# A change to a kernel

A Trainium2 kernel in Tile. Each change is traced through the code before it is run; then its result is given, and at the end why.

## The inputs

From the reference program:

~~~python
D_MODEL = 1024
BATCH = 1
SEQ = 2048
DEPTH = 2
N_MIXERS = 2
N_ATTN_LAYERS = (DEPTH + 1) // 2
N_POOL_LAYERS = DEPTH // 2
N_HEADS = 16
QK_NOPE_DIM = 64
QK_ROPE_DIM = 32
V_HEAD_DIM = 64
Q_LORA_RANK = 256
KV_LORA_RANK = 128
ROPE_THETA = 10000.0
Q_BLOCK = 128
POOL_WINDOWS = (2, 4, 8, 16)
N_POOL_GROUPS = 4
POOL_GROUP_DIM = D_MODEL // N_POOL_GROUPS
N_EXPERT_GROUPS = 8
EXPERTS_PER_GROUP = 8
N_EXPERTS = N_EXPERT_GROUPS * EXPERTS_PER_GROUP
TOP_K_IN_GROUP = 2
D_EXPERT = 256
EXPERT_BLOCK = 128
DEEPNORM_ALPHA = (2 * DEPTH) ** 0.25
DEEPNORM_BETA = (8 * DEPTH) ** -0.25
LN_EPS = 1e-5
RMS_EPS = 1e-6
kernel_name = 'mla_pool_hier_moe_deepnorm'
_drawn_inputs = setup_inputs
def setup_inputs(seed: int = 0) -> dict:
    key = jax.random.key(seed)
    ks = jax.random.split(key, 24)
    f32 = jnp.float32
    nrm = lambda k, shape, s: jax.random.normal(k, shape, f32) * s
    LAT = Q_LORA_RANK + KV_LORA_RANK + QK_ROPE_DIM
    return {
        'x': jax.random.normal(ks[0], (BATCH, SEQ, D_MODEL), f32),
        'positions': (jnp.arange(SEQ, dtype=jnp.int32)[None, :]
                      + jax.random.randint(ks[1], (BATCH, 1), 0, 4096, dtype=jnp.int32)),
        'ln_g': 1.0 + nrm(ks[2], (DEPTH, 2, D_MODEL), 0.02),
        'ln_b': nrm(ks[3], (DEPTH, 2, D_MODEL), 0.02),
        'mla_w_in': nrm(ks[4], (N_ATTN_LAYERS, D_MODEL, LAT), D_MODEL ** -0.5),
        'mla_q_norm': 1.0 + nrm(ks[5], (N_ATTN_LAYERS, Q_LORA_RANK), 0.02),
        'mla_w_uq': nrm(ks[6], (N_ATTN_LAYERS, Q_LORA_RANK, N_HEADS * (QK_NOPE_DIM + QK_ROPE_DIM)), Q_LORA_RANK ** -0.5),
        'mla_kv_norm': 1.0 + nrm(ks[7], (N_ATTN_LAYERS, KV_LORA_RANK), 0.02),
        'mla_w_ukv': nrm(ks[8], (N_ATTN_LAYERS, KV_LORA_RANK, N_HEADS * (QK_NOPE_DIM + V_HEAD_DIM)), KV_LORA_RANK ** -0.5),
        'mla_w_o': nrm(ks[9], (N_ATTN_LAYERS, N_HEADS * V_HEAD_DIM, D_MODEL), (N_HEADS * V_HEAD_DIM) ** -0.5 * DEEPNORM_BETA),
        'pool_w': nrm(ks[10], (N_POOL_LAYERS, N_POOL_GROUPS, POOL_GROUP_DIM, POOL_GROUP_DIM), POOL_GROUP_DIM ** -0.5 * DEEPNORM_BETA),
        'pool_b': nrm(ks[11], (N_POOL_LAYERS, D_MODEL), 0.02),
        'pool_scale': 1.0 + nrm(ks[12], (N_POOL_LAYERS, D_MODEL), 0.1),
        'moe_w_grp': nrm(ks[13], (DEPTH, D_MODEL, N_EXPERT_GROUPS), D_MODEL ** -0.5),
        'moe_b_grp': nrm(ks[14], (DEPTH, N_EXPERT_GROUPS), 0.01),
        'moe_w_exp': nrm(ks[15], (DEPTH, D_MODEL, N_EXPERTS), D_MODEL ** -0.5),
        'moe_b_exp': nrm(ks[16], (DEPTH, N_EXPERTS), 0.01),
        'moe_w1': nrm(ks[17], (DEPTH, N_EXPERTS, D_MODEL, D_EXPERT), D_MODEL ** -0.5),
        'moe_w3': nrm(ks[18], (DEPTH, N_EXPERTS, D_MODEL, D_EXPERT), D_MODEL ** -0.5),
        'moe_w2': nrm(ks[19], (DEPTH, N_EXPERTS, D_EXPERT, D_MODEL), D_EXPERT ** -0.5 * DEEPNORM_BETA),
    }
def setup_inputs(seed=0):
    import zlib
    import numpy as np
    out = dict(_drawn_inputs(seed))
    spreads = {}
    factors = {'mla_q_norm': 8.0,
     'mla_kv_norm': 8.0,
     'pool_b': 3.723,
     'moe_b_grp': 7.327,
     'moe_b_exp': 26.989}
    for name, (base, spread) in spreads.items():
        noise = np.random.default_rng([zlib.crc32(name.encode()), seed]).standard_normal(out[name].shape)
        drawn = base * np.exp(spread * noise) if base else spread * noise
        out[name] = __import__('jax').numpy.asarray(drawn.astype(out[name].dtype))
    for name, factor in factors.items():
        out[name] = (out[name] * factor).astype(out[name].dtype)
    return out
~~~

## The kernel

This version passes the check below. Parts that the changes do not touch are left out, as marked.

~~~python
import math
from contextlib import ExitStack
import numpy as np
import concourse.bass as bass
import concourse.tile as tile
from concourse import mybir
F32 = mybir.dt.float32
F32R = mybir.dt.float32r
BF16 = mybir.dt.bfloat16
I32 = mybir.dt.int32
U32 = mybir.dt.uint32
AF = mybir.ActivationFunctionType
ALU = mybir.AluOpType
AX = mybir.AxisListType
PSUM = bass.MemoryType.PSUM
DRAM = bass.MemoryType.DRAM
P = 128
S = 2048
D = 1024
NT = S // P
ND = D // P
# ... lines 22 to 42 left out
F = 256
NF = F // P
# ... lines 45 to 49 left out
QL = 256
# ... lines 51 to 53 left out
TB = 512
# ... lines 55 to 58 left out
LN_EPS = 1e-5
ALPHA = 4 ** 0.25
TWO_PI = 2 * math.pi
PI_LO = 3.1415925
def groups():
# ... lines 64 to 66 left out
    line = [(p, q) for p in range(AT3, AT2) for q in range(3)]
    threes = [line[i:i + NQ] for i in range(0, len(line), NQ)]
    line = [(p, q) for p in range(AT2 + AT4, NE) for q in range(2)]
# ... lines 70 to 77 left out
    work = mid.pop(0)
    for i in range(len(big)):
        for part in (small, big, mid if i % 3 == 1 else []):
            if part:
                work = work + part.pop(0)
# ... lines 83 to 85 left out
GROUPS, WORK = groups()
G = len(GROUPS)
LINE = list(dict.fromkeys(p for g in WORK for p, _ in GROUPS[g]))
ENDS = [max(i for i, g in enumerate(WORK) if any(x == p for x, _ in GROUPS[g])) for p in LINE]
def block_runs():
# ... lines 91 to 98 left out
    for (_, j, q), run in found.items():
        ps, gs = [p for p, _ in run], [g for _, g in run]
# ... lines 101 to 106 left out
def make_consts(tc, pool):
    nc = tc.nc
    c = Consts()
    c.ident = pool.tile([P, P], F32, name="ident")
    nc.gpsimd.memset(c.ident, 1.0)
    nc.gpsimd.affine_select(c.ident, c.ident, pattern=[[-1, P]], compare_op=ALU.is_equal, fill=0.0,
                            base=0, channel_multiplier=1)
# ... lines 114 to 131 left out
    c.half = pool.tile([P, 2], F32, name="half")
# ... lines 133 to 138 left out
def run_slots(starts):
    starts = {k: list(v) for k, v in starts.items()}
    active = []
    slot = min(starts)
    while active or any(k >= slot for k in starts):
        active += starts.pop(slot, [])
        for g in list(active):
            try:
                next(g)
            except StopIteration:
                active.remove(g)
        slot += 1
# ... lines 151 to 161 left out
def rsqrt(nc, pool, v):
    e, n = nc.vector, v.shape[1]
    y = pool.tile([P, n], I32, name="rsq_y", bufs=4)
    e.tensor_scalar(y, v.bitcast(I32), -0.5, 1597463007.0, op0=ALU.mult, op1=ALU.add)
    yf = y.bitcast(F32)
    h = pool.tile([P, n], F32, name="rsq_h", bufs=4)
    e.tensor_scalar(h, v, -0.5, None, op0=ALU.mult)
    t = pool.tile([P, n], F32, name="rsq_t", bufs=4)
    for i in range(3):
        if n == 1:
            e.tensor_scalar(t, yf, yf, h, op0=ALU.mult, op1=ALU.mult)
        else:
            e.tensor_tensor(t, yf, yf, op=ALU.mult)
            e.tensor_tensor(t, t, h, op=ALU.mult)
        e.scalar_tensor_tensor(v if i == 2 else yf, t, 1.5, yf, op0=ALU.add, op1=ALU.mult)
def rope_tables(tc, pool, w, positions, freq, cs):
    nc = tc.nc
    g, v = nc.gpsimd, nc.vector
    cos = pool.tile([P, S], F32, name="cos")
    sin = pool.tile([P, S], F32, name="sin")
    nf = DR // 2
    n = S * nf // P
    def stages():
# ... lines 185 to 215 left out
        for j in range(P // DR):
            rows = slice(j * DR, (j + 1) * DR)
# ... lines 218 to 221 left out
def projections(tc, c, I, QN, QR, K, KR, V, CS, after):
    nc = tc.nc
    with ExitStack() as ctx, ExitStack() as ctxa:
        pa = ctxa.enter_context(tc.tile_pool(name="pj0", bufs=2, reuse_waits="tile"))
        psa = ctxa.enter_context(tc.tile_pool(name="pj_ps0", bufs=2, space=PSUM, reuse_waits="tile"))
        p1 = ctx.enter_context(tc.tile_pool(name="pj1", bufs=1, side="right", reuse_waits="tile"))
        p2 = ctx.enter_context(tc.tile_pool(name="pj2", bufs=2, side="right", reuse_waits="tile"))
        ps = ctx.enter_context(tc.tile_pool(name="pj_ps", bufs=2, side="right", space=PSUM, reuse_waits="tile"))
        xr = {}
        def load_x(t):
            xr[t] = pa.tile([P, ND, 256], F32, name="xr")
            for j in range(2 if t == 0 else 1):
                sl = slice(j * P, (j + 1) * P) if t == 0 else slice(0, 256)
                nc.sync.dma_start(xr[t][:, :, sl], I["xT"][:, t * P:t * P + 256].rearrange("(k p) t -> p k t", p=P)[:, :, sl])
                yield
        def wtiles(pool, shape, nm):
            return [pool.tile(shape, F32R, name=nm + s, bufs=1) for s in "HL"]
        def wsplit(wt, ap, lo_engine=None, width=1024):
            rows = max(1, width // wt[0].shape[2])
            for i in range(0, wt[0].shape[1], rows):
                ks = slice(i, i + rows)
# ... lines 243 to 257 left out
        def latents(t):
            b, tt = divmod(t, TB // P)
            if t % 2 == 0 and t > 0:
                yield from load_x(t)
            yield from wait_stages(4)
# ... lines 263 to 265 left out
            for h in range(2):
                hs = slice(4 * h, 4 * h + 4)
# ... lines 268 to 275 left out
            sq = pa.tile([P, QL], F32, name="sq", bufs=1)
            ss = pa.tile([P, 2], F32, name="ss")
            nc.scalar.activation(sq, pl[:, 0:QL], AF.Square, accum_out=ss[:, 0:1])
            nc.scalar.activation(sq[:, 0:KL], pl[:, QL:QL + KL], AF.Square, accum_out=ss[:, 1:2])
            yield
            rs = pa.tile([P, 2], F32, name="rs")
            for i, n in enumerate((QL, KL)):
                nc.vector.tensor_scalar(rs[:, i:i + 1], ss[:, i:i + 1], 1.0 / n, RMS_EPS, op0=ALU.mult, op1=ALU.add)
            rsqrt(nc, pa, rs)
            yield
            ln = pa.tile([P, LAT], F32, name="ln")
            nc.vector.tensor_scalar(ln[:, QL:QL + KL], pl[:, QL:QL + KL], rs[:, 1:2], None, op0=ALU.mult)
            nc.vector.tensor_copy(ln[:, QL + KL:], pl[:, QL + KL:])
            nc.scalar.activation(ln[:, 0:QL], pl[:, 0:QL], AF.Copy, scale=rs[:, 0:1])
# ... lines 290 to 295 left out
            for i in range(3):
                nc.tensor.transpose(pc[:, i, :], ln[:, i * P:(i + 1) * P], c.ident)
            nc.tensor.transpose(pc[:DR, 3, :], ln[:, QL + KL:], c.ident)
            yield
            sl = slice(tt * P, (tt + 1) * P)
            for i in range(3):
                nc.scalar.activation(cH[:, i, sl], pc[:, i, :], AF.Copy, scale=gq[:, i:i + 1])
            yield
            for i in range(3):
                nc.vector.scalar_tensor_tensor(cL[:, i, sl], pc[:, i, :], gq[:, i:i + 1], cH[:, i, sl].bitcast(F32),
                                               op0=ALU.mult, op1=ALU.subtract)
            nc.vector.tensor_copy(kr[:, sl], pc[:DR, 3, :])
        def proj(b, col, w, ks, c0):
            cH, cL, kr = cc[b]
            pt = ps.tile([P, TB], F32, name="pt", bufs=4)
            n = 0
            cs = slice(col * P, (col + 1) * P)
# ... lines 313 to 331 left out
        def key_rope(b, tb):
            ky = p2.tile([P, TB], F32, name="qy")
            yield from rope(ky[:DR], cc[b][2], DR, tb)
# ... lines 335 to 343 left out
        def query_rope(b, tb, i):
# ... lines 345 to 347 left out
            yield from rope(y, pt, P, tb)
            nc.sync.dma_start(QR[4 * i:4 * i + 4, :, tb].rearrange("h d t -> (h d) t"), y)
        def value(b, tb, tt):
            cH, cL, kr = cc[b]
            v = p2.tile([P, H * DV], F32, name="v")
            sl = slice(tt * P, (tt + 1) * P)
            pvs = []
            for j in range(2):
                pv = ps.tile([P, TB], F32, name="pt", bufs=4)
                pvs.append(pv)
                cs = slice(H * DN + j * TB, H * DN + (j + 1) * TB)
                for n, (a, w) in enumerate(((cH, wkv[0]), (cL, wkv[0]), (cH, wkv[1]))):
                    nc.tensor.matmul(pv, a[:, 2, sl], w[:, 0, cs], start=(n == 0), stop=(n == 2))
# ... lines 361 to 363 left out
            t0 = b * TB + tt * P
            nc.sync.dma_start(V[t0:t0 + P, :], v)
        def jobs(b):
            tb = slice(b * TB, (b + 1) * TB)
# ... lines 368 to 375 left out
        def at(slot, g):
            starts.setdefault(slot, []).append(g)
        at(0, load_x(0))
        at(0, wsplit(win, I["w_in"]))
        for t in range(4):
            at(4 + 4 * t, latents(t))
        at(ROPE_AT, rope_stages)
        at(10, wsplit(wkv, I["w_ukv"], nc.gpsimd))
        at(14, wsplit(wuq, I["w_uq"], nc.gpsimd))
        base = 4 + 4 * 3 + 17
        per = 27
        for b in range(NB):
            for i, j in enumerate(jobs(b)):
                at(base + b * per + i, j)
            if b + 1 < NB:
                for i in range(4):
                    at(base + b * per - 11 + 7 * i, latents(4 * b + 4 + i))
        def behind():
            ctxa.close()
            for i, _ in enumerate(after()):
                if i % 2:
                    yield
        at(base + 3 * per + LATE, behind())
        run_slots(starts)
class Router:
    def __init__(self, tc, c, pool, work, psum, psum1, w_grp, b_grp, w_exp, b_exp, tag):
        nc = tc.nc
        self.tc, self.nc, self.c = tc, nc, c
        self.work, self.psum = work, psum
# ... lines 405 to 412 left out
        self.exp_ = pool.tile([P, NT, 2], F32, name=f"rexp{tag}")
        self.pos = pool.tile([P, NT, 2], F32, name=f"rpos{tag}")
        self.val = pool.tile([P, NT, 2, 2], F32, name=f"rval{tag}")
        for k in range(2):
            nc.gpsimd.tensor_scalar(self.val[:, :, k, 0], c.tok1, 1.0, float(k * S), op0=ALU.mult, op1=ALU.add)
# ... lines 418 to 423 left out
    def tile(self, t, xT):
        nc, c, w = self.nc, self.c, self.work
# ... lines 426 to 443 left out
        nc.scalar.activation(ge, lg[:, 0:NG], AF.Exp, bias=ngm, accum_out=gs)
# ... lines 445 to 449 left out
        nc.vector.tensor_reduce(es, tmp, axis=AX.X, op=ALU.add)
# ... lines 451 to 460 left out
        ps = w.tile([P, 1], F32, name="ps", bufs=4)
        nc.scalar.activation(pe, em[:, 0:2], AF.Exp, bias=nem, accum_out=ps)
        den = w.tile([P, 1], F32, name="den", bufs=4)
        nc.vector.tensor_tensor(den, ps, gs, op=ALU.mult)
# ... lines 465 to 477 left out
        if t in (FIRST_ORDER_AT, ORDER_AT):
            twice = w.tile([P, 2, NE], BF16, name="oh", bufs=4)
            sums = self.ohsum.unsqueeze(1).broadcast_to([P, 2, NE])
            if t == ORDER_AT:
                nc.vector.tensor_tensor(twice, sums, self.mark.unsqueeze(1).broadcast_to([P, 2, NE]), op=ALU.add)
            else:
                nc.vector.tensor_copy(twice, sums)
# ... lines 485 to 487 left out
        for k in range(2):
            nc.vector.scalar_tensor_tensor(rk[:, k], oh[:, k], 1.0, pr, op0=ALU.mult, op1=ALU.mult, accum_out=self.pos[:, t, k:k + 1])
        yield
        for k in range(2):
# ... lines 492 to 496 left out
            nc.tensor.matmul(self.ptab, ov.rearrange("p v e -> p (v e)"), ohp, start=(t == 0 and k == 0),
                             stop=(t == NT - 1 and k == 1))
    def arrange(self, twice, last):
        nc, c, w = self.nc, self.c, self.work
# ... lines 501 to 507 left out
        above = w.tile([P, 2, NE], F32, name="ov", bufs=2)[:, 0]
        nc.vector.tensor_scalar(above, every, mine, None, op0=ALU.is_gt)
        rank = w.tile([P, 1], F32, name="erank", bufs=1)
        nc.vector.tensor_reduce(rank, above, axis=AX.X, op=ALU.add)
        col = rank
        if last:
            col = w.tile([P, 1], F32, name="ecol", bufs=1)
            at = w.tile([P, 1], F32, name="late", bufs=1)
            nc.vector.tensor_scalar(at, rank, NPRE - 0.5, float(AT3 + NPRE), op0=ALU.is_lt, op1=ALU.mult)
            nc.vector.tensor_scalar(col, rank, AT3 + NPRE - 0.5, float(-NPRE), op0=ALU.is_lt, op1=ALU.mult)
            nc.vector.tensor_tensor(col, col, at, op=ALU.add)
            nc.vector.tensor_tensor(col, col, rank, op=ALU.add)
        perm = self.perm if last else w.tile([P, 2, NE], F32, name="ov", bufs=2)
        for v in range(2 if last else 1):
            nc.vector.tensor_scalar(perm[:, v, :], c.iota[:, 0:NE], col, c.half[:, v:v + 1], op0=ALU.is_equal, op1=ALU.mult)
# ... lines 523 to 537 left out
        nc.vector.tensor_scalar(diag, c.ident[0:NE, 0:NE], near[0:NE], None, op0=ALU.mult)
# ... lines 539 to 541 left out
    def finish(self, pool, tag):
        nc, c, w = self.nc, self.c, self.work
        flat = w.tile([P, RANKS], F32, name="ohp", bufs=2)
        nc.vector.tensor_copy(flat, self.ptab)
        pf = self.psum.tile([P, 2, G], F32, name="plog")
# ... lines 547 to 549 left out
        val = w.tile([P, 2, G], F32, name="fval", bufs=1)
        nc.vector.tensor_copy(val, pf)
        self.isrc, self.idst = slot_rows(nc, w, pool, val[:, 0, :], G, tag)
        self.gate = pool.tile([P, G], F32, name=f"gate{tag}")
        nc.vector.tensor_copy(self.gate, val[:, 1, :])
def slot_rows(nc, w, pool, val, n, tag):
    if val.space != bass.MemoryType.SB:
# ... lines 557 to 564 left out
    nc.vector.tensor_scalar(hi, d, S - 0.5, float(-S), op0=ALU.is_gt, op1=ALU.mult)
# ... lines 566 to 570 left out
class Attention:
    def __init__(self, tc, c, QN, QR, K, KR, V, M, R, OT):
        self.tc, self.nc, self.c = tc, tc.nc, c
        self.QN, self.QR, self.K, self.KR, self.V, self.M, self.R, self.OT = QN, QR, K, KR, V, M, R, OT
        self.kt, self.vs, self.qs, self.live = {}, {}, {}, {}
        self.ready, self.loaded = set(), set()
        self.order = [(hp, b) for hp in range(H // 2) for b in range(NB)]
        self.ctx = ExitStack()
        self.maxima_of_all = self.all_maxima()
    def pool(self, name, bufs, **kw):
        return self.ctx.enter_context(self.tc.tile_pool(name=name, bufs=bufs, reuse_waits="tile", **kw))
    def begin(self):
# ... lines 583 to 585 left out
        self.psm = self.pool("at_psm", 2, space=PSUM)
# ... lines 587 to 602 left out
    def new_keys(self, pool, *heads):
        for h in heads:
            self.kt[h] = pool.tile([DQ + 1, 2, S], F32R, name=f"k{h}")
            self.nc.gpsimd.memset(self.kt[h][DQ:DQ + 1, 0].bitcast(F32), 1.0)
    def load_pair(self, hp, b):
        nc = self.nc
        tb = slice(b * TB, (b + 1) * TB)
        self.loaded.add((hp, b))
        if b == 0:
            self.vs[hp] = self.pq.tile([P, NT, P], F32, name="vt")
# ... lines 613 to 622 left out
    def load_queries(self, hp, b):
        nc = self.nc
        tb = slice(b * TB, (b + 1) * TB)
# ... lines 626 to 631 left out
    def maxima(self, hp, b):
# ... lines 633 to 638 left out
        for tt in range(4):
            for j in range(2):
                kh = self.kt[(2 * hp + j) % 4]
                for ch in range(b + 1):
                    n = TB if ch < b else (tt + 1) * P
                    pm = self.psm.tile([P, TB], F32, name="pm", bufs=2)
                    nm = max(n, 2 * P)
                    nc.tensor.matmul(pm[:, :nm], q[0:DQ, j, 0, tt * P:(tt + 1) * P],
                                     kh[0:DQ, 0, ch * TB:ch * TB + nm], start=True, stop=True)
                    if ch == b:
                        nc.vector.tensor_tensor(pm[:, n - P:n], pm[:, n - P:n], self.maskb, op=ALU.add)
                    nc.vector.tensor_reduce(mx[:, j, tt, ch:ch + 1], pm[:, :n], axis=AX.X, op=ALU.max)
                    yield
        mc = self.pq.tile([P, 2, 4], F32, name="mc")
        nc.vector.tensor_reduce(mc, mx, axis=AX.X, op=ALU.max)
# ... lines 654 to 656 left out
        nc.tensor.transpose(pt[:8, :P], mc.rearrange("p j t -> p (j t)"), self.c.ident)
# ... lines 658 to 664 left out
    def all_maxima(self):
        for i, x in enumerate(self.order):
            if 0 < i + 1 < len(self.order) and self.order[i + 1] != (0, NB - 1):
                self.load_queries(*self.order[i + 1])
            yield from self.maxima(*x)
    def finish(self, hp, b, po, acc):
        nc = self.nc
        yield
        pl = self.ps.tile([P, TB], F32, name="sc", bufs=4)
# ... lines 674 to 682 left out
        else:
            nc.scalar.copy(rl, pl)
            nc.scalar.copy(o, po)
            sums, recs = self.R[hp, b, 0], self.R[hp, b, 1]
            nc.sync.dma_start(sums.rearrange("(j t) -> j t", j=2), rl[0:P:DV])
            yield
            r8 = self.p2.tile([P, 8], F32, name="r8")
            nc.sync.dma_start(r8, sums.rearrange("(p t) -> p t", p=P))
# ... lines 691 to 704 left out
    def scores(self, hp, b, k):
# ... lines 706 to 710 left out
        ks = slice(k * P, (k + 1) * P)
        pe = self.p2.tile([P, 2, TB], F32, name="pe", bufs=4) if k else self.p2.tile([P, 2, TB], F32, name="acc", bufs=3)
        for j in range(2):
            kk = self.kt[(2 * hp + j) % 4]
            sc = self.ps.tile([P, TB], F32, name="sc", bufs=4)
# ... lines 716 to 736 left out
    def run(self, wo):
# ... lines 738 to 741 left out
        self.pso = self.pool("at_pso", 2, space=PSUM)
        self.ps = self.pool("at_ps", 2, space=PSUM)
# ... lines 744 to 746 left out
        for i, (hp, b, k) in enumerate(steps):
# ... lines 748 to 754 left out
            while (hp, b) not in self.ready:
# ... lines 756 to 759 left out
            for g in list(active):
                if next(g, g) is g:
                    active.remove(g)
            pending.append((hp, b, k, pe, c0))
            if len(pending) > 2:
                for _ in range(2):
                    g = self.apply(*pending.pop(0))
                    if g:
                        active.append(g)
        while pending:
            g = self.apply(*pending.pop(0))
            if g:
                active.append(g)
# ... lines 773 to 775 left out
        self.ctx.close()
def normalize(nc, w, z, total):
    nm = w.tile([P, 1], F32, name="lnnm", bufs=4)
    if total.shape[1] == 2:
        nc.vector.tensor_scalar(nm, total[:, 0:1], total[:, 1:2], -1.0 / D, op0=ALU.add, op1=ALU.mult)
    else:
        nc.vector.tensor_scalar(nm, total, -1.0 / D, None, op0=ALU.mult)
    yield
    sq = w.tile([P, D], BF16, name="lnsq", bufs=1)
    rs = w.tile([P, 1], F32, name="lnrs", bufs=4)
    nc.scalar.activation(sq, z, AF.Square, bias=nm, accum_out=rs)
    yield
    nc.vector.tensor_scalar(rs, rs, 1.0 / D, LN_EPS, op0=ALU.mult, op1=ALU.add)
    rsqrt(nc, w, rs)
    nb = w.tile([P, 1], F32, name="lnnb", bufs=4)
    nc.vector.tensor_tensor(nb, nm, rs, op=ALU.mult)
    yield
    nc.scalar.activation(z, z, AF.Identity, bias=nb, scale=rs)
class Norm:
    def __init__(self, tc, pool, work, g, b, tag, queue=None, tiles=None):
        nc = tc.nc
        self.nc, self.work = nc, work
        queue = queue or nc.scalar
        self.g, self.b = tiles or (pool.tile([P, D], F32, name=f"ln{x}{tag}") for x in "gb")
        queue.dma_start(self.g, g.partition_broadcast(P))
        queue.dma_start(self.b, b.partition_broadcast(P))
    def __call__(self, dst, z, total, engine=None):
        nc = self.nc
        yield from normalize(nc, self.work, z, total)
        yield
        (engine or nc.gpsimd).tensor_tensor(z, z, self.g, op=ALU.mult)
        yield
        nc.vector.tensor_tensor(dst, z, self.b, op=ALU.add)
def transposed(nc, c, ps, work, x, out):
    xT = work.tile([P, ND, P], F32, name="rxT")
    out.append(xT)
    for half in range(2):
        pt = ps.tile([P, 4, P], F32, name="rpt", bufs=2)
        for j in range(4):
            k = half * 4 + j
            nc.tensor.transpose(pt[:, j, :], x[:, k * P:(k + 1) * P], c.ident)
        yield
        nc.scalar.copy(xT[:, half * 4:half * 4 + 4, :], pt)
class OutWeights:
    def __init__(self, tc, I, pool):
        self.nc, self.w_o = tc.nc, I["w_o"]
        self.parts = [self.pair(pool, k) for k in range(NWO)]
        self.first = pool.tile([P, 2, ND, P], F32R, name="ofirst")
    @staticmethod
    def pair(pool, k):
        return [pool.tile([P, D], F32R, name=f"wo{s}{k}") for s in "HL"]
# ... lines 827 to 832 left out
def output_projection(tc, c, I, wo, OT, X1, rt_pool, prefetch):
    nc = tc.nc
    with ExitStack() as ctx:
        p1 = ctx.enter_context(tc.tile_pool(name="op1", bufs=1, reuse_waits="tile"))
        ps = ctx.enter_context(tc.tile_pool(name="op_ps", bufs=2, space=PSUM, reuse_waits="tile"))
        ps1 = ctx.enter_context(tc.tile_pool(name="op_ps1", bufs=1, space=PSUM, reuse_waits="tile"))
        w = ctx.enter_context(tc.tile_pool(name="op2", bufs=2, reuse_waits="tile"))
        for k in range(NWO, ND):
            wo.parts.append(wo.pair(p1, k))
            wo.fill(k, w.tile([P, D], F32, name="z", bufs=4))
        rt = Router(tc, c, rt_pool, w, ps, ps1, I["w_grp"][0], I["b_grp"][0], I["w_exp"][0], I["b_exp"][0], "0")
        norm = Norm(tc, p1, w, I["ln_g"][0, 0], I["ln_b"][0, 0], "00")
        loads = []
        os = [wo.first, p1.tile([P, 2, ND, P], F32R, name="osecond")]
        def token_tile(t):
            sl = slice(t * P, (t + 1) * P)
            o = os[t % 2]
            if t:
                wo.load(o, OT, t)
            z = w.tile([P, D], F32, name="z", bufs=4)
            loads.append(nc.sync.dma_start(z, I["x"][sl, :]))
            total = w.tile([P, 2], F32, name="total", bufs=4)
            yield
            for half in range(2):
                pz = ps.tile([P, 512], F32, name="pz", bufs=3)
                hs = slice(half * 512, half * 512 + 512)
                n = 0
                for k in range(ND):
                    for a, b in ((0, 0), (1, 0), (0, 1)):
                        nc.tensor.matmul(pz, o[:, a, k, :], wo.parts[k][b][:, hs], start=(n == 0), stop=(n == 3 * ND - 1))
                        n += 1
                yield
                nc.vector.scalar_tensor_tensor(z[:, hs], z[:, hs], ALPHA, pz, op0=ALU.mult, op1=ALU.add,
                                               accum_out=total[:, half:half + 1])
            yield from norm(z, z, total, nc.vector if t == NT - 1 else None)
            nc.scalar.dma_start(X1[sl, :], z)
            yield
            xT = []
            yield from transposed(nc, c, ps1, w, z, xT)
            yield
            yield from rt.tile(t, lambda k: xT[0][:, k, :])
        starts = tile_slots(token_tile, WO_AHEAD)
        starts.setdefault(FETCH_AT, []).append(prefetch(lambda: rt, lambda: loads[-1]))
# ... lines 876 to 892 stand in the diff
    out += [ya, total]
class PoolMixer:
    def __init__(self, tc, c, I, pool):
        self.tc, self.c, self.I = tc, c, I
        self.band = [pool.tile([P, 4, n], F32, name=f"band{i}") for i, n in enumerate((P, P, REACH))]
        self.pw = pool.tile([P, 4, 2, F], F32, name="pw")
        self.ag = pool.tile([P, D], F32, name="ag")
        self.gcol = pool.tile([P, ND], F32, name="gcol")
        self.cpair = pool.tile([P, D], F32R, name="cpair")
        self.csel = pool.tile([P, P], F32R, name="csel")
    def build(self, row, square):
        nc, c, I = self.tc.nc, self.c, self.I
        pw, ag, gcol, cpair = self.pw, self.ag, self.gcol, self.cpair
        nc.scalar.dma_start(pw, I["pool_w"].rearrange("g (k p) d -> p g k d", p=P))
        nc.scalar.dma_start(gcol, I["ln_g"][0, 1].rearrange("(k p) -> p k", p=P))
        nc.scalar.dma_start(ag, I["ln_g"][0, 1].partition_broadcast(P))
        for g, win in enumerate((2, 4, 8, 16)):
            yield
            first, same, before = (b[:, g, :] for b in self.band)
            nc.gpsimd.affine_select(same, c.ones, pattern=[[1, P]], compare_op=ALU.is_ge, fill=0.0,
                                    base=0, channel_multiplier=-1)
# ... lines 914 to 919 left out
            nc.vector.tensor_tensor(first, first, c.ident, op=ALU.subtract)
            nc.vector.scalar_tensor_tensor(same, same, 1.0 / win, c.ident, op0=ALU.mult, op1=ALU.subtract)
# ... lines 922 to 930 left out
        nc.vector.tensor_scalar(ag, ag, ALPHA, None, op0=ALU.mult)
# ... lines 932 to 939 left out
        nc.vector.scalar_tensor_tensor(const, lb, ALPHA, const, op0=ALU.mult, op1=ALU.add)
# ... lines 941 to 943 left out
        nc.vector.tensor_tensor(one[:, 0:1], c.ident[:, 0:1], c.ident[:, HP:HP + 1], op=ALU.add)
        nc.vector.tensor_copy(self.csel, one[:, 0:1].broadcast_to([P, P]))
def pool_layer(tc, c, I, mixer, X1, Y, X3, rt_pool, prefetch):
    nc = tc.nc
    with ExitStack() as ctx:
        p1 = ctx.enter_context(tc.tile_pool(name="pl1", bufs=1, reuse_waits="tile"))
        ps = ctx.enter_context(tc.tile_pool(name="pl_ps", bufs=2, space=PSUM, reuse_waits="tile"))
        ps1 = ctx.enter_context(tc.tile_pool(name="pl_ps1", bufs=1, space=PSUM, reuse_waits="tile"))
        w = ctx.enter_context(tc.tile_pool(name="pl2", bufs=2, reuse_waits="tile"))
        band, pw, ag, cpair, csel = mixer.band, mixer.pw, mixer.ag, mixer.cpair, mixer.csel
        x2s, loads = {}, []
        n2 = rt = None
        def token_tile(t):
            sl = slice(t * P, (t + 1) * P)
            z = []
            yield from residual(nc, w, X1, Y, sl, z, loads)
            x2, total = z
            x2s[t] = x2
            yield from normalize(nc, w, x2, total)
            yield
            r = w.tile([P, D], F32, name="pres", bufs=4)
            nc.gpsimd.tensor_tensor(r, x2, ag, op=ALU.mult)
            pp = w.tile([P, ND, P], F32, name="pooled")
            for half in range(2):
                pt = ps1.tile([P, 4, P], F32, name="rpt", bufs=2)
                for j in range(4):
                    k = half * 4 + j
                    ks = slice(k * P, (k + 1) * P)
                    nc.tensor.matmul(pt[:, j, :], x2[:, ks], band[0 if t == 0 else 1][:, k // 2, :],
                                     start=True, stop=t == 0)
                    if t > 0:
                        nc.tensor.matmul(pt[:, j, 0:REACH], x2s[t - 1][:, ks], band[2][:, k // 2, :], start=False, stop=True)
                yield
                nc.scalar.copy(pp[:, half * 4:half * 4 + 4, :], pt)
            total = w.tile([P, 2], F32, name="ptotal", bufs=4)
            yield
            for half in range(2):
                hs = slice(half * 512, half * 512 + 512)
                pz = ps.tile([P, 2, F], F32, name="pz")
                nc.tensor.matmul(pz, csel, cpair[:, hs], start=True, stop=False)
                for i in range(2):
                    g = 2 * half + i
                    for k in range(2):
                        nc.tensor.matmul(pz[:, i, :], pp[:, 2 * g + k, :], pw[:, g, k, :], start=False, stop=(i == 1 and k == 1))
                yield
                nc.vector.scalar_tensor_tensor(r[:, hs], pz.rearrange("p a b -> p (a b)"), 1.0, r[:, hs],
                                               op0=ALU.mult, op1=ALU.add, accum_out=total[:, half:half + 1])
            yield from n2(r, r, total, nc.vector if t == NT - 1 else None)
            nc.scalar.dma_start(X3[sl, :], r)
            yield
            xT = []
            yield from transposed(nc, c, ps1, w, r, xT)
            yield
            yield from rt.tile(t, lambda k: xT[0][:, k, :])
        def setup():
            nonlocal n2, rt
            with tc.issue_after(loads[-1].ins):
                n2 = Norm(tc, p1, w, I["ln_g"][1, 0], I["ln_b"][1, 0], "10")
            rt = Router(tc, c, rt_pool, w, ps, ps1, I["w_grp"][1], I["b_grp"][1], I["w_exp"][1], I["b_exp"][1], "1")
            yield
        starts = tile_slots(token_tile, MIX_AHEAD)
        starts[3].append(setup())
        starts.setdefault(FETCH_AT, []).append(prefetch(lambda: rt, lambda: loads[-1]))
        run_slots(starts)
        rt.finish(rt_pool, "1")
    return rt
class Moe:
    def __init__(self, tc, c, X, Y, w1, w3, w2, wpool, tag):
        self.tc, self.nc, self.c = tc, tc.nc, c
        self.X, self.Y = X, Y
        self.w1, self.w3, self.w2 = w1, w3, w2
# ... lines 1015 to 1019 left out
    def load_up(self, e, pool):
        nc = self.nc
        w13 = pool.tile([P, 2, ND, F], F32, name="w13")
        for i, w in enumerate((self.w1, self.w3)):
            self.loaded = nc.sync.dma_start(w13[:, i].rearrange("p k f -> p (k f)"), w[e].rearrange("(p k) f -> p (k f)", p=P))
        return w13
    def load_down(self, e, pool):
        w2 = pool.tile([P, NF, D], F32, name="w2")
        self.loaded = self.nc.sync.dma_start(w2.rearrange("p k d -> p (k d)"), self.w2[e].rearrange("(p k) d -> p (k d)", p=P))
        return w2
    def spare(self, name):
        t = self.wpool.tile([P, 2, ND, F] if name == "w13" else [P, NF, D], F32, name=name)
        t = t.rearrange("p a b c -> p (a b c)" if name == "w13" else "p a b -> p (a b)")
        return [t[:, i:i + D] for i in range(0, t.shape[1], D)]
    def gather(self, xg, idx):
        self.last["Pool"] = self.nc.gpsimd.indirect_dma_start(
            out=xg, out_offset=None, in_=self.X, in_offset=bass.IndirectOffsetOnAxis(ap=idx, axis=0),
            bounds_check=S - 1, oob_is_err=False)
        return xg
    def scatter(self, y, idx):
        st = self.nc.gpsimd.indirect_dma_start(
            out=self.Y, out_offset=bass.IndirectOffsetOnAxis(ap=idx, axis=0), in_=y, in_offset=None,
            bounds_check=2 * S - 1, oob_is_err=False)
        for s in self.scat:
            self.tc.declare_no_dep(st.ins, s.ins, reason="every row of the result is written once")
        self.scat.append(st)
    def load_line(self, i):
        while len(self.up_w) < NE or len(self.down_w) < NE:
            nu, nd = len(self.up_w), len(self.down_w)
            room = {x: n < NE and (n < b or ENDS[n - b] < done) for x, n, b, done in
                    (("up", nu, self.nup, i), ("down", nd, self.ndown, i - 1))}
# ... lines 1051 to 1055 left out
            if kind == "up":
                self.up_w[p] = self.load_up(e, self.wpool if nu % self.nup < NW else self.extra)
            else:
                self.down_w[p] = self.load_down(e, self.wpool if nd % self.ndown < NW else self.extra)
    def turn(self, xg):
# ... lines 1061 to 1063 left out
        for half in range(2):
            pt = self.psum.tile([P, 4, P], F32, name="pt", bufs=2)
            for j in range(4):
                nc.tensor.transpose(pt[:, j, :], x[:, half * 4 + j, :], self.c.ident)
            (nc.vector.tensor_copy if half else nc.scalar.copy)(xT[:, half * 4:half * 4 + 4], pt)
        return xT
    def up(self, xT, ws, gate):
# ... lines 1071 to 1073 left out
        for k in range(ND):
            for j, w in enumerate(ws):
                js = slice(j * n, (j + 1) * n)
# ... lines 1077 to 1082 left out
    def turn_h(self, h):
# ... lines 1084 to 1086 left out
        for k in range(NF):
            nc.tensor.transpose(pt[:, k, :], x[:, k, :], self.c.ident)
# ... lines 1089 to 1091 left out
    def down(self, hT, ws):
        nc = self.nc
        y = self.pool.tile([P, D], F32, name="y", bufs=3)
        n = P // len(ws)
        for half in range(2):
            hs = slice(half * 512, half * 512 + 512)
            py = self.psum.tile([P, 512], F32, name="py", bufs=2)
            for k in range(NF):
                for j, w in enumerate(ws):
                    js = slice(j * n, (j + 1) * n)
                    nc.tensor.matmul(py[js], hT[:, k, js], w[:, k, hs], start=(k == 0), stop=(k == NF - 1), tile_position=(0, j * n))
            (nc.vector.tensor_copy if half else nc.scalar.copy)(y[:, hs], py)
        return y
    def prefetch(self, rt, last):
        while rt() is None or not rt().known:
            yield
        first = (NE - NPRE) // 2
        for i in range(NW):
            with self.tc.issue_after(last().ins):
                e = self.number(rt().first[0:1, first + i:first + i + 1])
                self.up_w[LINE[i]] = self.load_up(e, self.wpool)
                self.down_w[LINE[i]] = self.load_down(e, self.wpool)
            yield from wait_stages(3)
    def main(self, rt, pool, psum, extra, nup, ndown, at, aside):
        self.r, self.pool, self.psum = rt, pool, psum
        self.extra, self.nup, self.ndown = extra, nup, ndown
        nc, r = self.nc, rt
        self.xg = [pool.tile([P, D], F32, name=f"xg{i}", bufs=1) for i in range(3)]
        for t in self.xg:
            nc.gpsimd.memset(t, 0.0)
        def gather(i):
            if i < G:
# ... lines 1124 to 1128 left out
        for i in range(G + 1):
            if i < G:
# ... lines 1131 to 1140 left out
            if i + 1 < G:
                xT = self.turn(self.xg[(i + 1) % 3])
            if i < G:
                hT = self.turn_h(h)
            if i >= at:
                aside = aside() if i == at else aside
                with ExitStack() as behind:
                    for x in self.last.values():
                        behind.enter_context(self.tc.issue_after(x.ins))
                    next(aside, None)
    def counts(self):
# ... lines 1152 to 1170 left out
        thr = col("thr", S // P)
        nc.vector.tensor_scalar(thr, c.iota[:NE, 0:S // P], float(P), lim, op0=ALU.mult, op1=ALU.add)
        cmp = col("cmp", S // P)
        nc.vector.tensor_scalar(cmp, thr, cnt[:, 0:1], None, op0=ALU.is_lt)
        ov = col("ov1")
        nc.vector.tensor_reduce(ov, cmp, axis=AX.X, op=ALU.add)
# ... lines 1177 to 1181 left out
        member, after = col("member", NE), col("after", NE)
        nc.vector.tensor_scalar(member, c.iota[:NE, 0:NE], cum[:, 0:1], None, op0=ALU.is_ge)
        nc.vector.tensor_scalar(after, c.iota[:NE, 0:NE], cum[:, 1:2], None, op0=ALU.is_ge)
        nc.vector.tensor_tensor(member, member, after, op=ALU.subtract)
# ... lines 1186 to 1203 left out
        self.total = pool.tile([1, 1], I32, name="total", bufs=1)
        nc.vector.tensor_copy(self.total, pb[0:1, 0, 3 * NE:3 * NE + 1])
        self.jt = pool.tile([P, 1], F32, name="jt", bufs=1)
        nc.vector.memset(self.jt, 0.0)
    def table(self, expert, first, tag):
        nc, c, r, pool = self.nc, self.c, self.r, self.pool
        sel = pool.tile([P, NT * 2], F32, name="sel", bufs=1)
        nc.vector.tensor_scalar(sel, r.exp_.rearrange("p t k -> p (t k)"), expert, None, op0=ALU.is_equal)
        vs = pool.tile([P, NT * 2, 2], F32, name="vs", bufs=1)
        nc.vector.tensor_tensor(vs, r.val.rearrange("p t k v -> p (t k) v"),
                                sel.unsqueeze(2).broadcast_to([P, NT * 2, 2]), op=ALU.mult)
        pr = pool.tile([P, NT * 2], F32, name="prl", bufs=1)
        nc.vector.tensor_scalar(pr, r.pos.rearrange("p t k -> p (t k)"), first, None, op0=ALU.subtract)
        pt = self.psum.tile([P, NF, P], F32, name="pt2", bufs=1)
        for i in range(NT * 2):
            oh = pool.tile([P, P], F32, name="ohv", bufs=2)
            nc.vector.tensor_scalar(oh, c.iota[:, 0:P], pr[:, i:i + 1], None, op0=ALU.is_equal)
            nc.tensor.matmul(pt[:, 0, 0:2], oh, vs[:, i, :], start=(i == 0), stop=(i == NT * 2 - 1))
        g = pool.tile([P, 1], F32, name=f"govf{tag}", bufs=1)
        nc.vector.tensor_copy(g, pt[:, 0, 1:2])
        return (g, *slot_rows(nc, pool, pool, pt[:, 0, 0:1], 1, f"ovf{tag}"))
    def overflow(self):
        nc, tc, c, pool = self.nc, self.tc, self.c, self.pool
        why = "4096 choices leave fewer than 64 blocks without a slot, 69 tokens or more to each"
        n = nc.values_load(self.total, min_val=0, max_val=NE, skip_runtime_bounds_check_because=why)
        with tc.For_i(0, n):
            self.scat = []
            joh = pool.tile([P, NE], F32, name="joh", bufs=1)
            nc.vector.tensor_scalar(joh, c.iota[:, 0:NE], self.jt, None, op0=ALU.is_equal)
            jm = pool.tile([P, 2, NE], F32, name="jm", bufs=1)
            nc.vector.tensor_tensor(jm, self.bl, joh.unsqueeze(1).broadcast_to([P, 2, NE]), op=ALU.mult)
            eb = pool.tile([P, 2], F32, name="eb", bufs=1)
            nc.vector.tensor_reduce(eb, jm, axis=AX.X, op=ALU.add)
            nc.vector.tensor_scalar(self.jt, self.jt, 1.0, None, op0=ALU.add)
            ei = pool.tile([1, 1], I32, name="eit", bufs=1)
            nc.vector.tensor_copy(ei, eb[0:1, 0:1])
            e = self.number(ei)
            w13, w2 = self.load_up(e, self.wpool), self.load_down(e, self.wpool)
# ... lines 1242 to 1247 stand in the diff
        dp = ctx.enter_context(tc.tile_pool(name="dram", bufs=1, space=DRAM))
        cp = ctx.enter_context(tc.tile_pool(name="consts", bufs=1, reuse_waits="tile"))
        X1 = dp.tile([S, D], F32, name="X1")
        X3 = dp.tile([S, D], F32, name="X3")
        Y = [dp.tile([2 * S, D], F32, name=f"Y{i}") for i in range(2)]
        QN = dp.tile([H, DN, S], F32, name="QN")
        QR = dp.tile([H, DR, S], F32, name="QR")
        K = dp.tile([H, DN, S], F32, name="K")
        KR = dp.tile([DR, S], F32, name="KR")
        CS = dp.tile([4, DR // 2, S], F32, name="CS")
        V = dp.tile([S, H * DV], F32, name="V")
        M = dp.tile([H // 2, NB, 8, P], F32, name="M")
        R = dp.tile([H // 2, NB, 2, 2 * TB], F32, name="R")
        OT = dp.tile([2, H * DV, S], F32, name="OT")
        c = make_consts(tc, cp)
        rp = ctx.enter_context(tc.tile_pool(name="rt", bufs=1, reuse_waits="tile"))
        attn = Attention(tc, c, QN, QR, K, KR, V, M, R, OT)
        projections(tc, c, I, QN, QR, K, KR, V, CS, attn.begin)
        wos = ctx.enter_context(ExitStack())
        wo = OutWeights(tc, I, wos.enter_context(tc.tile_pool(name="wo", bufs=1, side="right", reuse_waits="tile")))
# ... lines 1268 to 1279 stand in the diff
        with ExitStack() as mix:
            pool = mix.enter_context(tc.tile_pool(name="mix", bufs=1, side="right", reuse_waits="tile"))
            mixer = PoolMixer(tc, c, I, pool)
            experts(0, rt, 5, 5, MIX_AT, mixer.build)
            rt = pool_layer(tc, c, I, mixer, X1, Y[0], X3, rp, moe[1].prefetch)
        norms, xs = [], []
        def ending(row, square):
            with tc.issue_after(moe[1].loaded.ins):
                gb = moe[1].spare("w2")
                norms.append(Norm(tc, None, None, I["ln_g"][1, 1], I["ln_b"][1, 1], "11", nc.sync, gb))
                for name in ("w13", "w13", "w2"):
                    for x in moe[1].spare(name):
# ... lines 1292 to 1309 stand in the diff
    a = {k: np.asarray(v) for k, v in inputs.items()}
    w_in = a["mla_w_in"][0]
    w_uq = a["mla_w_uq"][0].reshape(QL, H, DQ)
    w_ukv = a["mla_w_ukv"][0].reshape(KL, H, DN + DV)
    rot = w_uq[:, :, DN:]
    freq = np.power(np.float32(10000.0), -np.arange(0, DR, 2, dtype=np.float32) / np.float32(DR))
    arrays = {
        "xT": a["x"][0].T,
        "x": a["x"][0],
        "positions": np.tile(a["positions"][0].reshape(-1, S * DR // 2 // P), (DR // 2, 1)),
        "invf": np.repeat(freq, P // (DR // 2))[:, None],
        "w_in": w_in,
        "w_uq": np.concatenate([w_uq[:, :, :DN].reshape(QL, -1), rot.reshape(QL, -1)], axis=1),
        "w_ukv": np.concatenate([w_ukv[:, :, :DN].reshape(KL, -1), w_ukv[:, :, DN:].reshape(KL, -1)], axis=1),
        "q_norm": a["mla_q_norm"][0],
        "kv_norm": a["mla_kv_norm"][0],
        "w_o": a["mla_w_o"][0],
        "ln_g": a["ln_g"],
        "ln_b": a["ln_b"],
        "pool_w": a["pool_w"][0],
        "pool_b": a["pool_b"][0],
        "pool_scale": a["pool_scale"][0],
# ... lines 1332 to 1337 left out
        "w2": a["moe_w2"],
# ... lines 1339 to 1341 left out
    I = {k[3:-5]: nc.dram_tensor(k, v.shape, mybir.dt.from_np(v.dtype), kind="ExternalInput").ap()
         for k, v in arrays.items()}
    out = nc.dram_tensor("out_0_dram", (S, D), F32, kind="ExternalOutput").ap()
# ... lines 1345 to 1347 left out
    return r.results[0]["out_0_dram"].reshape(1, S, D)
~~~

## The check

Each version is built for the chip and then run in the instruction-level simulator with its race detector on. The run must end, and the outputs must be finite and agree with the reference within bounds. A version can fail by a data race, a semaphore race, a deadlock, NaN or inf, wrong values, a read of memory that it has not written, or a refusal by the build. The simulator fills memory that was never written with NaN and refuses most reads of bytes that still belong to an earlier tile. Tile gives a tile its slot at its first write; tiles of one tag take their slots in the order in which the code first writes them, while other ready work may be reordered; a deadlock over slots is found when the kernel is built.

## Change 1, to the kernel above

~~~diff
--- before.py
+++ after.py
@@ -876,17 +876,16 @@
         run_slots(starts)
         rt.finish(rt_pool, "0")
     return rt
-def residual(nc, w, X, Y, sl, out, loads, x=None, bufs=6, engine=None):
+def residual(nc, w, X, Y, sl, out, loads):
     t0 = sl.start
-    ya = w.tile([P, D], F32, name="rya", bufs=bufs)
+    ya = w.tile([P, D], F32, name="rya", bufs=6)
     nc.sync.dma_start(ya, Y[sl, :])
     yb = w.tile([P, D], F32, name="ryb")
     loads.append(nc.sync.dma_start(yb, Y[t0 + S:t0 + S + P, :]))
-    if x is None:
-        x = w.tile([P, D], F32, name="rx")
-        nc.sync.dma_start(x, X[sl, :])
+    x = w.tile([P, D], F32, name="rx")
+    nc.sync.dma_start(x, X[sl, :])
     yield
-    (engine or nc.gpsimd).tensor_tensor(ya, ya, yb, op=ALU.add)
+    nc.gpsimd.tensor_tensor(ya, ya, yb, op=ALU.add)
     yield
     total = w.tile([P, 1], F32, name="rtotal", bufs=4)
     nc.vector.scalar_tensor_tensor(ya, x, ALPHA, ya, op0=ALU.mult, op1=ALU.add, accum_out=total)
@@ -1242,6 +1241,45 @@
             g, isrc, idst = self.table(eb[:, 0:1], eb[:, 1:2], "")
             hT = self.turn_h(self.up(self.turn(self.gather(self.xg[0], isrc)), [w13], g))
             self.scatter(self.down(hT, [w2]), idst)
+def last_norm(tc, c, Y, xs, norm, out):
+    nc = tc.nc
+    with tc.tile_pool(name="fin", bufs=3, reuse_waits="tile") as w, tc.tile_pool(name="fin_ps", bufs=4, space=PSUM, reuse_waits="tile") as ps:
+        def pair(n):
+            t0 = 2 * n * P
+            y = []
+            for k in range(2):
+                y.append(w.tile([P, 2, D], F32, name=f"fy{k}"))
+                nc.sync.dma_start(y[k], Y[k * S + t0:k * S + t0 + 2 * P, :].rearrange("(i p) d -> p i d", p=P))
+            yield
+            sums = []
+            for i in range(2):
+                pz = ps.tile([P, 2, 512], F32, name="fz")
+                sums.append(pz)
+                for half in range(2):
+                    for k in range(2):
+                        nc.tensor.matmul(pz[:, half], c.ident, y[k][:, i, half * 512:half * 512 + 512], start=(k == 0), stop=(k == 1))
+            yield
+            z = y[0]
+            total = w.tile([P, 2], F32, name="ftotal")
+            for i in range(2):
+                nc.vector.scalar_tensor_tensor(z[:, i], xs[2 * n + i], ALPHA, sums[i].rearrange("p a b -> p (a b)"),
+                                               op0=ALU.mult, op1=ALU.add, accum_out=total[:, i:i + 1])
+            nm = w.tile([P, 2], F32, name="fnm")
+            nc.vector.tensor_scalar(nm, total, -1.0 / D, None, op0=ALU.mult)
+            yield
+            o = w.tile([P, 2, D], F32, name="fo")
+            rs = w.tile([P, 2], F32, name="frs")
+            for i in range(2):
+                sq = w.tile([P, D], BF16, name="fsq", bufs=1)
+                nc.scalar.activation(sq, z[:, i], AF.Square, bias=nm[:, i:i + 1], accum_out=rs[:, i:i + 1])
+                nc.vector.scalar_tensor_tensor(o[:, i], z[:, i], nm[:, i:i + 1], norm.g, op0=ALU.add, op1=ALU.mult)
+            yield
+            nc.vector.tensor_scalar(rs, rs, 1.0 / D, LN_EPS, op0=ALU.mult, op1=ALU.add)
+            rsqrt(nc, w, rs)
+            for i in range(2):
+                nc.vector.scalar_tensor_tensor(o[:, i], o[:, i], rs[:, i:i + 1], norm.b, op0=ALU.mult, op1=ALU.add)
+                nc.scalar.dma_start(out[t0 + i * P:t0 + (i + 1) * P, :], o[:, i])
+        run_slots({n: [pair(n)] for n in range(NT // 2)})
 def program(tc, I, out):
     nc = tc.nc
     with ExitStack() as ctx:
@@ -1268,12 +1306,14 @@
         attn.run(wo)
         wp = ctx.enter_context(tc.tile_pool(name="wp", bufs=3, reuse_waits="tile"))
         moe = [Moe(tc, c, X, Y[i], I["w1"][i], I["w3"][i], I["w2"][i], wp, str(i)) for i, X in enumerate((X1, X3))]
-        def experts(i, rt, nup, ndown, at, aside):
+        def experts(i, rt, nup, ndown, at, aside, behind=None):
             with tc.tile_pool(name="mp", bufs=2, reuse_waits="tile") as mp, tc.tile_pool(name="mps", bufs=2, space=PSUM, reuse_waits="tile") as mps:
                 with ExitStack() as ex:
                     xu = ex.enter_context(tc.tile_pool(name="wx", bufs=nup - NW, side="right", reuse_waits="tile"))
                     stages = lambda: aside(lambda: mp.tile([P, D], F32, name="y", bufs=3), lambda: mp.tile([P, P], F32, name="ohv", bufs=2))
                     moe[i].main(rt, mp, mps, xu, nup, ndown, at, stages)
+                if behind:
+                    behind()
                 moe[i].overflow()
         rt = output_projection(tc, c, I, wo, OT, X1, rp, moe[0].prefetch)
         wos.close()
@@ -1292,18 +1332,13 @@
                         nc.sync.dma_start(x, X3[len(xs) * P:(len(xs) + 1) * P, :])
                         xs.append(x)
             yield
-        experts(1, rt, 6, 6, G, ending)
-        with tc.tile_pool(name="fin2", bufs=6, reuse_waits="tile") as w:
-            norm = norms[0]
-            norm.work = w
-            def token_tile(t):
-                sl = slice(t * P, (t + 1) * P)
-                z = []
-                yield from residual(nc, w, X3, Y[1], sl, z, [], xs[t] if t < len(xs) else None, 8, nc.vector if t % 2 else None)
-                o = w.tile([P, D], F32, name="fo")
-                yield from norm(o, *z)
-                nc.scalar.dma_start(out[sl, :], o)
-            run_slots({t: [token_tile(t)] for t in range(NT)})
+        def rest():
+            pool = ctx.enter_context(tc.tile_pool(name="fx", bufs=1, side="right", reuse_waits="tile"))
+            while len(xs) < NT:
+                xs.append(pool.tile([P, D], F32, name=f"fx{len(xs)}"))
+                nc.sync.dma_start(xs[-1], X3[(len(xs) - 1) * P:len(xs) * P, :])
+        experts(1, rt, 6, 6, G, ending, rest)
+        last_norm(tc, c, Y[1], xs, norms[0], out)
 def kernel(**inputs):
     import concourse.bacc as bacc
     from concourse.bass_utils import run_bass_kernel_spmd
~~~

### Trace

1. Hunks in order.
 - `residual` loses `x`, `bufs`, `engine`. `rya` keeps 6 buffers, `x` always comes from tag `rx`, and the add is always on `nc.gpsimd`.
 - `last_norm` is new. SBUF pool `fin` (bufs=3) has tags fy0, fy1, ftotal, fnm, fo, frs, fsq and the rsq tags. PSUM pool `fin_ps` (bufs=4) has tag fz.
 - `experts` gains `behind`, called after the `wx` pool closes and before `overflow()`.
 - The `fin2` tail goes. `rest` opens pool `fx` on the right side and loads the remaining X3 rows; `last_norm` is called at the end.

2. `residual` callers. The printed remaining call is `residual(nc, w, X1, Y, sl, z, loads)`, seven positional arguments for seven parameters. The only printed call passing the dropped ones was in the removed tail. Defaults `bufs=6` and gpsimd equal the new constants, so `pool_layer` is unchanged.

3. How many x tiles exist when `rest` runs? `spare("w13")` views 2*8*256 = 4096 columns and cuts 4 slices of 1024. `spare("w2")` views 2048 columns and cuts 2. `gb` takes one w2 for norm.g and norm.b. The loop over `("w13", "w13", "w2")` gives 4+4+2 = 10 entries. `ending` runs because `main` is given at = G and its loop reaches i = G, where `next(aside, None)` advances the generator to its yield. So `norms` has one entry and `xs` ten before `behind()`.
 In `rest`, the first trip has len 10: the name is `fx10`, and the append makes 11. The DMA then reads rows `(11-1)*P : 11*P`, that is 1280 to 1408, which is tile 10. The middle trip, fx12, reads tile 12. The last trip makes len 16 and reads rows 1920 to 2048. Names are distinct, so bufs=1 never rotates. Sixteen entries match 2n+i for n up to 7.

4. Does `overflow` still have weight slots? `wp` has 3 slots for w13 and 3 for w2. The spares hold two of each to the end, leaving one of each for `load_up(e, self.wpool)` and `load_down`. The spares were already held across the loop by the old tail, and `fx` takes nothing from `wp`. No new demand arises.

5. Pool placement of `fx`. `mix` closed before `norms` was made, `wos` earlier, and `ex` closes just before `behind()`. The right side is therefore empty when `fx` opens. It needs 6*4 KiB = 24 KiB, less than the wx region of three-deep 16 and 8 KiB tiles if NW is 3. `fx` belongs to the outer `ctx` while `mp` closes earlier. Can a left pool close under a later right pool? In `projections`, `ctxa.close()` closes left pools while the right-side `p1`, `p2` and `ps` stay open, so the sides unwind separately.
 Could the fx DMAs overwrite weights still being read? With `reuse_waits="tile"` the new tiles still wait on the former tiles' releases, and those depend on all accessors. The wx readers are the matmuls of `main`, none in the loop, so a sync-queue DMA waiting there waits only on earlier work. No cycle forms.

6. SBUF total at the tail. `fin`: fy0 3*8, fy1 3*8, fo 3*8, fsq 2, together 74 KiB plus small columns. With fx 24 the total is 98 KiB. The removed pool took rya 32, ryb 24, rx 24, fo 24 and lnsq 2, or 106 KiB plus columns. The new tail is smaller.

7. PSUM. `[P, 2, 512]` F32 is 4096 bytes, two banks; four buffers are 16 KiB, all eight banks. Is anything else open? `mps` closes when `experts` returns, the pool_layer and output-projection stacks have exited, and `attn.run` ends with `self.ctx.close()`. All eight are available. Each matmul writes `pz[:, half]`, exactly one bank of 512 fp32 columns. `start=(k == 0)` clears only that bank, per the Trainium skill's PSUM page, so half 1 cannot disturb half 0. The two groups are sequential.

8. Matmul operands. The stationary operand is `c.ident`, F32 128x128; the moving one is F32 [128, 512], the allowed maximum. The result is ident.T @ y0 plus ident.T @ y1, the sum the removed tail's add gave. `rpt` matmuls in `pool_layer` also take F32 pairs, so the dtypes match an existing use.

9. The DVE add: `z[:, i]` = ALPHA*`xs` + `sums[i]`. One tensor input is in PSUM and one in SBUF, within the skill's limit of one PSUM tensor input. It reads 1024 columns across two banks; the advanced-details page allows reading several banks in one instruction. All shapes are [128, 1024]. The output replaces y[0][:, i], which PE reads in the previous stage; Tile's WAR tracking orders this, and the PSUM read itself depends on those matmuls. `accum_out` writes total[:, i], giving one sum per token.

10. Stage and slot walk of `run_slots`, five stages. Slot 0: pair 0 loads. Slot 1: pair 0 matmuls, pair 1 loads. Slot 3: pair 0 stage 3, pair 1 stage 2, pair 2 stage 1, pair 3 loads. fy0 has 3 buffers, so pair 3 takes pair 0's. The last use of z is in stage 3, and the older generator runs first in that slot, so the release precedes the request.
 fz: pair 2 at slot 3 takes pair 0's two buffers, read at slot 2. fo and frs live through stages 3 and 4; pair 3 needs them at slot 6, when pair 0 ended at slot 4. The last pair, 7, starts at slot 7 and ends at slot 11. fsq has one buffer, written only by ACT and never read, so each write waits only for the previous one. No slot cycle appears.

11. Arithmetic. nm = -total/1024. ACT sums (z+nm)^2 into rs[:, i]; both columns are written before `rsqrt` reads `rs`. With n = 2, `rsqrt` takes the tensor_tensor branch, as for the latents' `rs`. o = (z+nm)*g, then o*rstd + b: the same normalisation reordered. norm.g and norm.b are the spare w2 halves, loaded in `ending`. Each scalar column is [P, 1] F32 at partition 0.

12. DRAM sides. Y rows `k*S + t0` for 256 rows, viewed `(i p) d -> p i d`, put token t0+i*128+p in column i, matching `xs[2n+i]` and the output rows. The partition is dim 0 of y[k], later dims stay inside it. Last pair: t0 = 1792, k=1 ends at row 4096, the bound. The reads follow the scatters in `main` and `overflow`, written to the same DRAM tile and tracked. X3 was completely written by `pool_layer`.

13. Weighing. No fault was met. The riskiest new access is the fx load into space just left by `wx`, closed by the wait on the former tiles' releases; next is the full use of PSUM, closed by the end of the `with` that holds `mps`. What remains is builder behaviour not visible here, such as a pool outliving the loop. The forecast is a pass.

Verdict before the run: it passes the check (chance of passing: 87 in 100).

### Result

The version passed the check. It also gave the right result on a Trainium2 chip.

## Why change 1 passed

A near version deadlocked:

~~~text
DeadlockException: Deadlock detected!
Tile w13_26002 (needed by I-25978, BassTileLoopBlock from kernel.py::1228) is waiting for a slot of tag 'w13' (without tag= or offset=, a tile's tag is its name) of pool 'wp' (bufs=3); all of that tag's slots are held by w13_25949, w13_25954, w13_25962.
If the tiles on a line above must be live at the same time, raise bufs= for their tag or give some of them another tag.
  line 1373, in kernel: with tile.TileContext(nc) as tc:
~~~

From that version to this one:

~~~diff
--- before.py
+++ after.py
@@ -1307,5 +1307,5 @@
         wp = ctx.enter_context(tc.tile_pool(name="wp", bufs=3, reuse_waits="tile"))
         moe = [Moe(tc, c, X, Y[i], I["w1"][i], I["w3"][i], I["w2"][i], wp, str(i)) for i, X in enumerate((X1, X3))]
-        def experts(i, rt, nup, ndown, at, aside):
+        def experts(i, rt, nup, ndown, at, aside, behind=None):
             with tc.tile_pool(name="mp", bufs=2, reuse_waits="tile") as mp, tc.tile_pool(name="mps", bufs=2, space=PSUM, reuse_waits="tile") as mps:
                 with ExitStack() as ex:
@@ -1313,4 +1313,6 @@
                     stages = lambda: aside(lambda: mp.tile([P, D], F32, name="y", bufs=3), lambda: mp.tile([P, P], F32, name="ohv", bufs=2))
                     moe[i].main(rt, mp, mps, xu, nup, ndown, at, stages)
+                if behind:
+                    behind()
                 moe[i].overflow()
         rt = output_projection(tc, c, I, wo, OT, X1, rp, moe[0].prefetch)
@@ -1326,10 +1328,15 @@
                 gb = moe[1].spare("w2")
                 norms.append(Norm(tc, None, None, I["ln_g"][1, 1], I["ln_b"][1, 1], "11", nc.sync, gb))
-                for name in ("w13", "w13", "w2", "w13", "w2"):
+                for name in ("w13", "w13", "w2"):
                     for x in moe[1].spare(name):
                         nc.sync.dma_start(x, X3[len(xs) * P:(len(xs) + 1) * P, :])
                         xs.append(x)
             yield
-        experts(1, rt, 6, 6, G, ending)
+        def rest():
+            pool = ctx.enter_context(tc.tile_pool(name="fx", bufs=1, side="right", reuse_waits="tile"))
+            while len(xs) < NT:
+                xs.append(pool.tile([P, D], F32, name=f"fx{len(xs)}"))
+                nc.sync.dma_start(xs[-1], X3[(len(xs) - 1) * P:len(xs) * P, :])
+        experts(1, rt, 6, 6, G, ending, rest)
         last_norm(tc, c, Y[1], xs, norms[0], out)
 def kernel(**inputs):
~~~

The place closest to breaking is the pool `wp`, three slots per tag. After `main`, `overflow()` still needs a slot of each tag inside its loop: `w13, w2 = self.load_up(e, self.wpool), self.load_down(e, self.wpool)`. The spare tiles cannot be released before that, because `last_norm` reads `xs` and `norm.g`/`norm.b` after the loop.

The line that keeps it right is `for name in ("w13", "w13", "w2")`. With `gb` it holds two w13 and two w2, so one slot of each is left. It yields ten X3 tiles; `rest` puts the other six in pool `fx`, once `wx` has closed.

The near version had `("w13", "w13", "w2", "w13", "w2")`: all sixteen X3 tiles came from spares, three w13 and, with `gb`, three w2. The message says so: w13_26002, needed by the `BassTileLoopBlock`, waits while w13_25949, w13_25954 and w13_25962 hold all three slots. These are the three spares: tiles of one tag are first written in code order, and the spares are the last three w13 tiles before the loop.

The deciding rule, from the message, is that a tile waits while every slot of its tag is held. The code fixes the holders' lifetimes. The old tail kept the same three-name tuple and loaded the remaining rows through `rx`, so it was protected the same way.

The trace in hindsight. The forecast was right. Step 4 decided it: two spares of each tag are held to the end, leaving one for `load_up` and one for `load_down`, which is what the near version used up. Step 3's count of ten spares and six `fx` tiles agrees with the code. Step 13 ranked the `fx` load into space left by `wx` as the riskiest access and passed over the slot count of step 4. Step 5's region size rests on NW, a left-out value. The run settles the doubts about a pool outliving the loop and about the full use of PSUM, and the chip run gave the right result.

To carry over. When tiles borrowed from a weight pool stay live past a later loop, count the slots of each tag the borrowers hold and check that one remains for every tile the loop takes from that pool.
